# A change to a kernel

A Trainium2 kernel in Tile for eight cores. Each change is traced through the code before it is run; then its result is given, and at the end why.

## The reference

~~~python
import math
import jax, jax.numpy as jnp
from jax import lax
import numpy as np
D_MODEL = 1024
BATCH = 1
SEQ = 512
DEPTH = 1
D_MIX = D_MODEL
HGRN_HEADS = 4
HGRN_HEAD_DIM = 128
D_HGRN = HGRN_HEADS * HGRN_HEAD_DIM
HGRN_CHUNK = 64
TMLP_GROUPS = 4
TMLP_GROUP_DIM = 128
D_TMLP = TMLP_GROUPS * TMLP_GROUP_DIM
TMLP_CHUNK = 128
D_IN = 4 * D_HGRN + 2 * D_TMLP
N_EXPERT_GROUPS = 4
EXPERTS_PER_GROUP = 8
N_EXPERTS = N_EXPERT_GROUPS * EXPERTS_PER_GROUP
TOP_K_IN_GROUP = 2
D_EXPERT = 256
RMS_EPS = 1e-6
LN_EPS = 1e-5
F_FLOOR = 1e-30
kernel_name = "hybrid_hgrn2_tokenmlp_hmoe"
def rmsnorm(x, gain):
    x32 = x.astype(jnp.float32)
    y = x32 * lax.rsqrt(jnp.mean(x32 * x32, axis=-1, keepdims=True) + RMS_EPS)
    return y.astype(x.dtype) * gain
def hgrn2_mixer(q_raw, f_raw, i_raw, g_raw, lower_bound, g_norm):
    B, T, _ = q_raw.shape
    H, K, C = HGRN_HEADS, HGRN_HEAD_DIM, HGRN_CHUNK
    nC = T // C
    q = jax.nn.silu(q_raw.astype(jnp.float32))
    lb = lower_bound.astype(jnp.float32)
    f = lb + (1.0 - lb) * jax.nn.sigmoid(f_raw.astype(jnp.float32))
    log_f = jnp.log(jnp.maximum(f, F_FLOOR))
    k = 1.0 - f
    v = i_raw.astype(jnp.float32)
    def to_chunks(a):
        return a.reshape(B, nC, C, H, K).transpose(1, 0, 3, 2, 4)
    mask = jnp.tril(jnp.ones((C, C), dtype=bool))[:, :, None]
    def step(S, inp):
        qc, kc, vc, lfc = inp
        b = jnp.cumsum(lfc, axis=2)
        inter = jnp.einsum('bhtk,bhkv->bhtv', qc * jnp.exp(b), S)
        diff = b[:, :, :, None, :] - b[:, :, None, :, :]
        decay = jnp.where(mask, jnp.exp(jnp.where(mask, diff, 0.0)), 0.0)
        attn = jnp.einsum('bhtk,bhsk,bhtsk->bhts', qc, kc, decay)
        o = inter + jnp.einsum('bhts,bhsv->bhtv', attn, vc)
        b_end = b[:, :, -1, :]
        S = jnp.exp(b_end)[..., None] * S + jnp.einsum(
            'bhsk,bhsv->bhkv', kc * jnp.exp(b_end[:, :, None, :] - b), vc)
        return S, o
    S0 = jnp.zeros((B, H, K, K), jnp.float32)
    _, o = lax.scan(step, S0, (to_chunks(q), to_chunks(k), to_chunks(v), to_chunks(log_f)))
    o = o.transpose(1, 0, 3, 2, 4).reshape(B, T, H, K)
    o = rmsnorm(o, g_norm.astype(jnp.float32))
    g = jax.nn.silu(g_raw.astype(jnp.float32)).reshape(B, T, H, K)
    return (o * g).reshape(B, T, D_HGRN).astype(q_raw.dtype)
def token_mlp_mixer(u_raw, v_raw, ln_g, ln_b, w_s, b_s):
    B, T, _ = u_raw.shape
    G, Cg, P = TMLP_GROUPS, TMLP_GROUP_DIM, TMLP_CHUNK
    nC = T // P
    u = jax.nn.gelu(u_raw, approximate=False).reshape(B, nC, P, G, Cg)
    v = jax.nn.gelu(v_raw, approximate=False).reshape(B, nC, P, G, Cg)
    v32 = v.astype(jnp.float32)
    mu = jnp.mean(v32, axis=-1, keepdims=True)
    var = jnp.mean(jnp.square(v32 - mu), axis=-1, keepdims=True)
    vn = ((v32 - mu) * lax.rsqrt(var + LN_EPS)).astype(v.dtype)
    vn = vn * ln_g.reshape(G, Cg) + ln_b.reshape(G, Cg)
    w = jnp.where(jnp.tril(jnp.ones((P, P), dtype=bool))[None], w_s, 0.0)
    mixed = jnp.einsum('gts,bnsgc->bntgc', w, vn) + b_s.T[None, None, :, :, None]
    return (u * mixed).reshape(B, T, D_TMLP)
def hierarchical_moe(h, w_router_group, w_router_expert, w_gate, w_up, w_down):
    B, T, D = h.shape
    hf = h.reshape(B * T, D)
    p_group = jax.nn.softmax(jnp.einsum('nd,dg->ng', hf, w_router_group).astype(jnp.float32), axis=-1)
    g_idx = jnp.argmax(p_group, axis=-1)
    p_sel = jnp.max(p_group, axis=-1)
    e_logits = jnp.einsum('nd,de->ne', hf, w_router_expert).astype(jnp.float32)
    e_logits = e_logits.reshape(-1, N_EXPERT_GROUPS, EXPERTS_PER_GROUP)
    in_group = jnp.take_along_axis(e_logits, g_idx[:, None, None], axis=1)[:, 0, :]
    top_vals, top_idx = lax.top_k(in_group, TOP_K_IN_GROUP)
    w_top = p_sel[:, None] * jax.nn.softmax(top_vals, axis=-1)
    e_idx = g_idx[:, None] * EXPERTS_PER_GROUP + top_idx
    combine = jnp.sum(jax.nn.one_hot(e_idx, N_EXPERTS, dtype=jnp.float32) * w_top[..., None], axis=1)
    combine = combine.astype(h.dtype).reshape(B, T, N_EXPERTS)
    def per_sequence(args):
        hb, cb = args
        hid = jax.nn.silu(jnp.einsum('td,edf->tef', hb, w_gate)) * jnp.einsum('td,edf->tef', hb, w_up)
        return jnp.einsum('tef,efd->td', hid * cb[..., None], w_down)
    return lax.map(per_sequence, (h, combine))
def setup_float32(seed: int = 0) -> dict:
    key = jax.random.key(0)
    ks = jax.random.split(key, 20)
    f32 = jnp.float32
    nrm = lambda k, shape, scale: jax.random.normal(k, shape, f32) * scale
    gain = lambda k, shape: 1.0 + 0.05 * jax.random.normal(k, shape, f32)
    P = TMLP_CHUNK
    return {
        "x": jax.random.normal(ks[0], (BATCH, SEQ, D_MODEL), f32),
        "lb_logits": nrm(ks[1], (DEPTH, D_HGRN), 0.5),
        "norm_mix": gain(ks[2], (DEPTH, D_MODEL)),
        "w_in": nrm(ks[3], (DEPTH, D_MODEL, D_IN), D_MODEL ** -0.5),
        "hgrn_norm": gain(ks[4], (DEPTH, HGRN_HEAD_DIM)),
        "tmlp_ln_g": gain(ks[5], (DEPTH, D_TMLP)),
        "tmlp_ln_b": nrm(ks[6], (DEPTH, D_TMLP), 0.02),
        "w_spatial": nrm(ks[7], (DEPTH, TMLP_GROUPS, P, P), 0.5 * P ** -0.5),
        "b_spatial": 1.0 + nrm(ks[8], (DEPTH, TMLP_GROUPS, P), 0.05),
        "w_out": nrm(ks[9], (DEPTH, D_MIX, D_MODEL), D_MIX ** -0.5),
        "norm_ffn": gain(ks[10], (DEPTH, D_MODEL)),
        "w_router_group": nrm(ks[11], (DEPTH, D_MODEL, N_EXPERT_GROUPS), D_MODEL ** -0.5),
        "w_router_expert": nrm(ks[12], (DEPTH, D_MODEL, N_EXPERTS), D_MODEL ** -0.5),
        "w_gate": nrm(ks[13], (DEPTH, N_EXPERTS, D_MODEL, D_EXPERT), D_MODEL ** -0.5),
        "w_up": nrm(ks[14], (DEPTH, N_EXPERTS, D_MODEL, D_EXPERT), D_MODEL ** -0.5),
        "w_down": nrm(ks[15], (DEPTH, N_EXPERTS, D_EXPERT, D_MODEL), D_EXPERT ** -0.5),
        "norm_final": gain(ks[16], (D_MODEL,)),
    }
def reference_float32(x, lb_logits, norm_mix, w_in, hgrn_norm, tmlp_ln_g, tmlp_ln_b, w_spatial, b_spatial,
              w_out, norm_ffn, w_router_group, w_router_expert, w_gate, w_up, w_down, norm_final):
    p = jax.nn.softmax(lb_logits.astype(jnp.float32), axis=0)
    lower_bounds = jnp.cumsum(p, axis=0) - p[0:1]
    splits = [D_HGRN, 2 * D_HGRN, 3 * D_HGRN, 4 * D_HGRN, 4 * D_HGRN + D_TMLP]
    for layer in range(DEPTH):
        h = rmsnorm(x, norm_mix[layer])
        z = jnp.einsum('btd,de->bte', h, w_in[layer])
        q_r, f_r, i_r, g_r, u_r, v_r = jnp.split(z, splits, axis=-1)
        y_hgrn = hgrn2_mixer(q_r, f_r, i_r, g_r, lower_bounds[layer], hgrn_norm[layer])
        y_tmlp = token_mlp_mixer(u_r, v_r, tmlp_ln_g[layer], tmlp_ln_b[layer],
                                 w_spatial[layer], b_spatial[layer])
        y = jnp.concatenate([y_hgrn, y_tmlp], axis=-1)
        x = x + jnp.einsum('bte,ed->btd', y, w_out[layer])
        h = rmsnorm(x, norm_ffn[layer])
        x = x + hierarchical_moe(h, w_router_group[layer], w_router_expert[layer],
                                 w_gate[layer], w_up[layer], w_down[layer])
    return rmsnorm(x, norm_final)
_drawn_inputs = setup_float32
def setup_float32(seed=0):
    import zlib
    import numpy as np
    out = dict(_drawn_inputs(seed))
    spreads = {}
    factors = {'tmlp_ln_g': 2.734, 'tmlp_ln_b': 5.56}
    for name, (base, spread) in spreads.items():
        noise = np.random.default_rng([zlib.crc32(name.encode()), seed]).standard_normal(out[name].shape)
        drawn = base * np.exp(spread * noise) if base else spread * noise
        out[name] = __import__('jax').numpy.asarray(drawn.astype(out[name].dtype))
    for name, factor in factors.items():
        out[name] = (out[name] * factor).astype(out[name].dtype)
    return out
def setup_inputs():
    return {k: jnp.asarray(v).astype(jnp.bfloat16) for k, v in setup_float32(0).items()}
def reference(**inputs):
    out = reference_float32(**{k: v.astype(jnp.float32) for k, v in inputs.items()})
    return jax.tree.map(lambda v: v.astype(jnp.bfloat16), out)
~~~

## The kernel

This version passes the check below. Parts that the changes do not touch are left out, as marked.

~~~python
import numpy as np
import ml_dtypes
import concourse.bass as bass
import concourse.tile as tile
from concourse import mybir
BF = mybir.dt.bfloat16
F32 = mybir.dt.float32
ACT = mybir.ActivationFunctionType
ALU = mybir.AluOpType
AX = mybir.AxisListType
GROUPS = [list(range(8))]
STEP = 64
EPS_RMS = 1e-6
EPS_LN = 1e-5
LOGF_FLOOR = -69.07755278982137
def input_shard_spec():
    s8 = ("core_a", "core_b", "hbm")
    return {
        "w_gate": (None, s8, None, None),
        "w_up": (None, s8, None, None),
        "w_down": (None, s8, None, None),
    }
def _consts():
    P = 128
    cols = []
    off = {}
    def add(name, arr):
        off[name] = sum(c.shape[1] for c in cols)
        cols.append(np.asarray(arr, np.float32).reshape(P, -1))
    i = np.arange(P)
    s, t = i[:, None], i[None, :]
    M = np.zeros((P, 8, P))
    for l in range(7):
        m = 1 << l
        mid = (i // (2 * m)) * 2 * m + m
        right = i >= mid
        q = (s >= mid[None, :]) & (s <= t)
        k = (s > t) & (s < mid[None, :])
        M[:, l, :] = np.where(right[None, :], q, k)
    M[:, 7, :] = s <= t
    add("M", M)
# ... lines 42 to 44 left out
    mask = np.zeros((P, 6, 32))
    sl = (i % 32)[:, None]
    tl = np.arange(32)[None, :]
    for l in range(5):
        m = 1 << l
# ... lines 50 to 52 left out
    add("mask", mask)
    add("bm", (i[:, None] // 32 == i[None, :] // 32))
    add("iota", np.broadcast_to(np.repeat(np.arange(1, 65), 4)[None, :], (P, 256)))
    arr = np.concatenate(cols, 1).astype(ml_dtypes.bfloat16)
    idb = np.eye(P).astype(ml_dtypes.bfloat16)
    f32c = np.concatenate([(s % 64 == t % 64) / 1024.0, np.eye(P)], 1).astype(np.float32)
    return arr, off, idb, f32c
def kernel(tc, ins, outs):
# ... lines 61 to 72 left out
    with es:
        W = es.enter_context(tc.tile_pool(name="W", bufs=1))
        S = es.enter_context(tc.tile_pool(name="S", bufs=1))
        PS = es.enter_context(tc.tile_pool(name="PS", bufs=8, space=bass.MemoryType.PSUM))
# ... lines 77 to 86 left out
        def psum(shape, dt=F32):
            return PS.tile(shape, dt, tag="b", name="b")
# ... lines 89 to 91 left out
        xn = W.tile([128, 4, 1024], BF, name="xn")
        idt = W.tile([128, 128], BF, name="idt")
        cb = W.tile([128, carr.shape[1]], BF, name="cb")
        wA = W.tile([128, 6, 8, 128], BF, name="wA")
        gmb = W.tile([128, 8], BF, name="gmb")
        def load_w(idx, col):
            nc.sync.dma_start(
                out=wA[:, idx], in_=win[:, bass.ds(hd * 128 + col, 128)].rearrange("(p k) c -> p k c", k=8)
            )
        D = nc.sync.dma_start
# ... lines 102 to 105 left out
        FF, II, QQ, GG, UU, VV = range(6)
# ... lines 107 to 110 left out
        jt = W.tile([128, 1], F32, name="jt")
        D(out=jt[:], in_=j_dram[bass.ds(jj, 1), :, :].rearrange("o p f -> p (o f)"))
        load_w(GG, 1536)
        wsn = W.tile([128, 128], BF, name="wsn")
        D(out=wsn[:], in_=ins["w_spatial"][0, bass.ds(hd, 1), :, :].rearrange("o t s -> (o t) s"))
        load_w(VV, 2560)
        lng = W.tile([128, 128], BF, name="lng")
        D(out=lng[:], in_=ins["tmlp_ln_g"][0, bass.ds(hd * 128, 128)].partition_broadcast(128))
        lnb = W.tile([128, 128], BF, name="lnb")
        D(out=lnb[:], in_=ins["tmlp_ln_b"][0, bass.ds(hd * 128, 128)].partition_broadcast(128))
        vb2 = W.tile([128, 2], BF, name="vb2")
# ... lines 122 to 124 left out
        wo = W.tile([128, 8, 1024], BF, name="wo")
        wod = ins["w_out"][0].rearrange("(k p) d -> p k d", p=128)
        cf = W.tile([128, 256], F32, name="cf")
        xo = W.tile([128, 512], BF, name="xo")
        wrg = W.tile([128, 4, 2, 4], BF, name="wrg")
        wre = W.tile([128, 4, 2, 32], BF, name="wre")
        gfc = W.tile([128, 2, 2, 2], BF, name="gfc")
        gf = W.tile([128, 512], BF, name="gf")
        gl = W.tile([128, 512], BF, name="gl")
        D(out=wo[:, 4:8], in_=wod[:, 4:8])
        for dh in range(2):
            D(
                out=xo[dh * 64 : dh * 64 + 64, :],
                in_=xf.rearrange("(c t) d -> c t d", t=128)[:, bass.ds(pid * 16, 16), dh * 512 : dh * 512 + 512],
            )
        D(out=wo[:, 0:4], in_=wod[:, 0:4])
        D(out=cf[:], in_=p_dram[:])
        wg = W.tile([128, 4, 8, 256], BF, name="wg")
# ... lines 143 to 145 left out
        D(out=gfc[:], in_=ins["norm_ffn"][0].rearrange("(h q p b) -> p (h q) b", h=2, q=2, b=2))
        for dh in range(2):
            D(
                out=gf[dh * 64 : dh * 64 + 64, :],
                in_=ins["norm_ffn"][0, dh * 512 : dh * 512 + 512].partition_broadcast(64),
            )
        wu = W.tile([128, 4, 8, 256], BF, name="wu")
        wd = W.tile([128, 2, 2, 2, 4, 256], BF, name="wd")
        wd_in = ins["w_down"][0].rearrange("e (k p) (h q f) -> q k h p e f", p=128, h=2, q=2)
        def load_g(e):
            nc.sync.dma_start(out=wg[:, e], in_=ins["w_gate"][0, e].rearrange("(k p) f -> p k f", p=128))
        def load_u(e):
            nc.sync.dma_start(out=wu[:, e], in_=ins["w_up"][0, e].rearrange("(k p) f -> p k f", p=128))
        def load_e(e):
            load_g(e)
            load_u(e)
        def C(name, n=128):
            return cb[:, off[name] : off[name] + n]
# ... lines 164 to 166 left out
        A = W.tile([128, 2, 128], BF, name="A")
        zero = W.tile([128, 256], BF, name="zero")
        nc.vector.memset(zero[:], 0.0)
        epsr = W.tile([128, 1], F32, name="epsr")
        nc.vector.memset(epsr[:], EPS_RMS)
        mhalf = W.tile([128, 4], F32, name="mhalf")
        nc.gpsimd.memset(mhalf[:], -0.5)
        pwarm = S.tile([128, 4], F32, name="pwarm")
        nc.gpsimd.tensor_tensor(pwarm[:], mhalf[:], mhalf[:], ALU.mult)
        nc.gpsimd.tensor_tensor(pwarm[:], pwarm[:], mhalf[:], ALU.pow)
        def rsq(name, dst, src, scale, eps):
            n = src.shape[-1]
            tmp = S.tile([128, n], F32, name=name)
            nc.vector.tensor_scalar(tmp[:], src, scale, eps, ALU.mult, ALU.add)
            return nc.gpsimd.tensor_tensor(dst, tmp[:], mhalf[:, 0:n], ALU.pow)
        def in_order(*insts):
            for first, then in zip(insts, insts[1:]):
                tc.add_manual_dep(
                    then.ins,
                    first.ins.name,
                    mybir.DependencyInfo(mybir.DependencyClass.NoSync, mybir.DependencyReason.DATA),
                    reason="Pool order",
                )
        def rsq_act(name, dst, src, scale):
            n = src.shape[-1]
            tmp = S.tile([128, n], F32, name=name)
            nc.scalar.activation(out=tmp[:], in_=src, func=ACT.Ln, scale=scale, bias=epsr[:])
            nc.scalar.activation(out=dst, in_=tmp[:], func=ACT.Exp, scale=-0.5)
        def warm(n, dep=None):
            pw = psum([128, 256])
            for i in range(n):
                src = zero[:] if dep is None else dep
                nc.tensor.matmul(
                    pw[:, 0 : src.shape[-1]], lhsT=zero[:, 0:128], rhs=src, start=True, stop=True
                )
        warm(18, zero[:, 0:256])
        gmix = W.tile([128, 8], F32, name="gmix")
        nc.vector.tensor_copy(gmix[:], gmb[:])
        ssq = S.tile([128, 4], F32, name="ssq")
        rst = S.tile([128, 4], F32, name="rst")
        nrst = S.tile([128, 4], F32, name="nrst")
        hrst = S.tile([128, 4], F32, name="hrst")
        junk = S.tile([128, 1024], BF, name="junk")
        QE = S.tile([128, 2, 8, 128], BF, name="QE")
        junk2 = QE[:, 0].rearrange("p l t -> p (l t)")
        xT = S.tile([128, 8, 512], BF, name="xT")
        def xpose(c0):
            for k2 in range(4):
# ... lines 215 to 221 left out
                for kk in range(2):
# ... lines 223 to 226 left out
                    else:
                        nc.vector.tensor_scalar(dst, p[:, kk, :], gmix[:, k : k + 1], None, ALU.mult)
        def rowsq(c0):
            nc.scalar.activation(out=junk[:], in_=xn[:, c0, :], func=ACT.Square, accum_out=ssq[:, c0 : c0 + 1])
            nc.vector.tensor_tensor_reduce(
                junk2, xn[:, c0 + 1, :], xn[:, c0 + 1, :], 1.0, 0.0, ALU.mult, ALU.add, ssq[:, c0 + 1 : c0 + 2]
            )
        def proj(dst, c, idx):
            for k in range(8):
                nc.tensor.matmul(
                    dst, lhsT=xT[:, k, c * 128 : c * 128 + 128], rhs=wA[:, idx, k], start=(k == 0), stop=(k == 7)
                )
        def proj2(c0, idx):
            z = psum([128, 2, 128])
            for ci in range(2):
                proj(z[:, ci], c0 + ci, idx)
            return z
# ... lines 244 to 247 left out
        rsq_act("rs", rst[:], ssq[:], 1.0 / 1024)
        nc.vector.tensor_scalar(nrst[:], rst[:], -1.0, None, ALU.mult)
        nc.gpsimd.tensor_scalar(hrst[:], rst[:], 0.5, None, ALU.mult)
        kb = S.tile([128, 4, 128], BF, name="kb")
        lf = S.tile([128, 4, 128], BF, name="lf")
        vb = S.tile([128, 4, 128], BF, name="vb")
        fe = S.tile([128, 4, 128], F32, name="fe")
        fL = S.tile([128, 4, 128], F32, name="fL")
        fs = S.tile([128, 4, 128], F32, name="fs")
        def fexp(c0, zf):
            for ci in range(2):
                nc.scalar.activation(
                    out=fe[:, c0 + ci], in_=zf[:, ci], func=ACT.Exp, scale=nrst[:, c0 + ci : c0 + ci + 1]
                )
        def vpath(c0, zi):
            for ci in range(2):
                c = c0 + ci
                nc.scalar.activation(out=vb[:, c], in_=zi[:, ci], func=ACT.Copy, scale=rst[:, c : c + 1])
        E = S.tile([128, 2, 8, 128], BF, name="E")
        KE = S.tile([128, 2, 7, 128], BF, name="KE")
        qe = S.tile([128, 2, 128], F32, name="qe")
        qL = S.tile([128, 2, 128], F32, name="qL")
        qb = S.tile([128, 2, 128], BF, name="qb")
        kT = S.tile([128, 2, 128], BF, name="kT")
        qT = S.tile([128, 2, 128], BF, name="qT")
        def flog(c0):
            sl = slice(c0, c0 + 2)
            nc.scalar.activation(out=fL[:, sl], in_=fe[:, sl], func=ACT.Ln, bias=1.0)
        def fmin(c0):
            sl = slice(c0, c0 + 2)
            eng = nc.vector if c0 else nc.gpsimd
            eng.tensor_scalar(fe[:, sl], fe[:, sl], float(2.0**60), None, ALU.min)
        def fsig(c0):
            sl = slice(c0, c0 + 2)
            nc.scalar.activation(out=fs[:, sl], in_=fL[:, sl], func=ACT.Exp, scale=-1.0)
        def flf(c0, zf):
            sl = slice(c0, c0 + 2)
            for ci in range(2):
                c = c0 + ci
                nc.vector.scalar_tensor_tensor(lf[:, c], zf[:, ci], nrst[:, c : c + 1], fL[:, c], ALU.mult, ALU.max)
            nc.vector.tensor_scalar(lf[:, sl], lf[:, sl], -LOGF_FLOOR, None, ALU.min)
        def fk(c0):
            sl = slice(c0, c0 + 2)
            eng = nc.vector if c0 else nc.gpsimd
            eng.tensor_scalar(kb[:, sl], fs[:, sl], -1.0, 1.0, ALU.mult, ALU.add)
        def decay(ci, hf):
            pd = psum([128, 4, 128])
            nc.tensor.matmul(
                pd[:],
                lhsT=lf[:, 2 + ci],
                rhs=cb[:, off["M"] + hf * 512 : off["M"] + hf * 512 + 512],
                start=True,
                stop=True,
            )
            nc.scalar.activation(out=E[:, ci, hf * 4 : hf * 4 + 4], in_=pd[:], func=ACT.Exp, scale=-1.0)
        def ke_mul(ci):
            nc.vector.tensor_mul(KE[:, ci], E[:, ci, 0:7], kT[:, ci].unsqueeze(1).broadcast_to([128, 7, 128]))
        def qe_mul(ci):
            nc.vector.tensor_mul(QE[:, ci], E[:, ci], qT[:, ci].unsqueeze(1).broadcast_to([128, 8, 128]))
# ... lines 307 to 316 left out
        for ci in range(2):
            c = 2 + ci
            nc.scalar.activation(out=qe[:, ci], in_=zq[:, ci], func=ACT.Exp, scale=nrst[:, c : c + 1])
        nc.vector.tensor_scalar(qe[:], qe[:], float(2.0**60), None, ALU.min)
        fsig(2)
        decay(0, 0)
# ... lines 323 to 331 left out
        wT = W.tile([128, 128], BF, name="wT")
        nc.vector.tensor_mul(wT[:], pws[:], C("incl"))
        zi_h = proj2(0, II)
        for ci in range(2):
            c = 2 + ci
            nc.vector.scalar_tensor_tensor(
                qb[:, ci], zq[:, ci], rst[:, c : c + 1], qL[:, ci], ALU.mult, ALU.mult
            )
        nc.vector.tensor_copy(kT[:], pkT[:])
# ... lines 341 to 350 left out
        for l0, l1 in ((0, 4), (4, 7)):
            nc.gpsimd.tensor_tensor(
                KE[:, 1, l0:l1],
                E[:, 1, l0:l1],
                kT[:, 1].unsqueeze(1).broadcast_to([128, l1 - l0, 128]),
                ALU.mult,
            )
        ke_mul(0)
# ... lines 359 to 365 left out
        am = S.tile([128, 2, 6, 32], BF, name="am")
        ad = S.tile([128, 2, 32], BF, name="ad")
        Ab = S.tile([128, 2, 4, 32], BF, name="Ab")
# ... lines 369 to 392 left out
        nc.tensor.matmul(pk[:, 1, :], lhsT=C("suf"), rhs=lf[:, 1], start=True, stop=True)
        nc.tensor.matmul(pk[:, 2, :], lhsT=C("suf"), rhs=lf[:, 2], start=True, stop=True)
        ke = S.tile([128, 3, 128], BF, name="ke")
        nc.scalar.activation(out=ke[:], in_=pk[:], func=ACT.Exp, scale=-1.0)
        nc.scalar.preload_act_table_set("gelu_and_others")
        zg = proj2(2, GG)
        scores(1)
        prs = psum([128, 1])
        nc.tensor.matmul(prs[:], lhsT=wT[:], rhs=C("ones", 1), start=True, stop=True)
        vcol = W.tile([128, 2], F32, name="vcol")
        nc.gpsimd.tensor_copy(vcol[:], vb2[:])
        rs_w = S.tile([128, 1], F32, name="rs_w")
        nc.vector.tensor_copy(rs_w[:], prs[:])
        B2 = S.tile([128, 128], F32, name="B2")
        nc.gpsimd.tensor_scalar(B2[:], lnb[:], rs_w[:], vcol[:, 0:1], ALU.mult, ALU.add)
        kd = S.tile([128, 3, 128], BF, name="kd")
        nc.vector.tensor_mul(kd[:], ke[:], kb[:, 0:3])
        uv = S.tile([128, 2, 2, 128], F32, name="uv")
        def gelu(m, z):
            for ci in range(2):
                nc.scalar.activation(out=uv[:, m, ci], in_=z[:, ci], func=ACT.Gelu, scale=rst[:, 2 + ci : 3 + ci])
        gelu(0, zv)
        pu = psum([128, 2, 128])
        nc.tensor.matmul(pu[:, 0], lhsT=kd[:, 0], rhs=vb[:, 0], start=True, stop=False)
        nc.tensor.matmul(pu[:, 0], lhsT=kd[:, 1], rhs=vb[:, 1], start=False, stop=True)
        nc.tensor.matmul(pu[:, 1], lhsT=kd[:, 2], rhs=vb[:, 2], start=True, stop=True)
        zu = proj2(2, UU)
        warm(5)
        bst = S.tile([128, 2, 6], F32, name="bst")
        mv = S.tile([128, 2, 2], F32, name="mv")
        lnr = S.tile([128, 2], F32, name="lnr")
        vn = S.tile([128, 2, 128], BF, name="vn")
        S0 = S.tile([128, 128], BF, name="S0")
        S1 = S.tile([128, 128], BF, name="S1")
        bend = S.tile([128, 1], F32, name="bend")
        for ci in range(2):
            nc.vector.tensor_mul(am[:, ci], sc[ci][:], C("mask", 192).rearrange("p (l t) -> p l t", t=32))
        for ci in range(2):
            nc.vector.bn_stats(bst[:, ci], uv[:, 0, ci])
        for ci in range(2):
            with nc.allow_low_precision(reason="scores feed a bf16 matmul"):
                nc.vector.tensor_reduce(ad[:, ci], am[:, ci].rearrange("p l t -> p t l"), AX.X, ALU.add)
        for ci in range(2):
            nc.vector.bn_aggr(mv[:, ci], bst[:, ci])
        for ci in range(2):
            nc.vector.tensor_mul(
                Ab[:, ci],
                C("bm").rearrange("p (b t) -> p b t", t=32),
                ad[:, ci].unsqueeze(1).broadcast_to([128, 4, 32]),
            )
        pool_ln = rsq("lnt", lnr[:], mv[:, :, 1], 1.0, EPS_LN)
        nc.vector.tensor_scalar(S0[:], pu[:, 0], jt[:], None, ALU.mult)
        nc.vector.tensor_copy(bend[:], E[:, 0, 7, 127:128])
        for ci in range(2):
            nc.vector.tensor_add(A[:, ci], xc[:, ci], Ab[:, ci].rearrange("p b t -> p (b t)"))
        nc.vector.scalar_tensor_tensor(S1[:], S0[:], bend[:], pu[:, 1], ALU.mult, ALU.add)
        th = S.tile([128, 2, 128], F32, name="th")
        gs_ = S.tile([128, 2, 128], F32, name="gs_")
        for ci in range(2):
            c = 2 + ci
            nc.scalar.activation(out=th[:, ci], in_=zg[:, ci], func=ACT.Tanh, scale=hrst[:, c : c + 1])
            nc.scalar.activation(out=gs_[:, ci], in_=zg[:, ci], func=ACT.Copy, scale=hrst[:, c : c + 1])
        pool_th = nc.gpsimd.tensor_tensor(th[:], th[:], gs_[:], ALU.mult)
        pool_gs = nc.gpsimd.tensor_tensor(gs_[:], th[:], gs_[:], ALU.add)
        ysend = S.tile([128, 2, 256], BF, name="ysend")
        oss = S.tile([128, 2], F32, name="oss")
        orr = S.tile([128, 2], F32, name="orr")
        po = psum([128, 2, 128])
        warm(5)
        for ci in range(2):
            nc.tensor.matmul(po[:, ci], lhsT=QE[:, ci, 7], rhs=(S0 if ci == 0 else S1)[:], start=True, stop=False)
            nc.tensor.matmul(po[:, ci], lhsT=A[:, ci], rhs=vb[:, 2 + ci], start=False, stop=True)
        warm(5)
        gelu(1, zu)
        ulg = S.tile([128, 2, 128], F32, name="ulg")
        uB = S.tile([128, 2, 128], F32, name="uB")
        nc.vector.tensor_tensor(ulg[:], uv[:, 1], lng[:].unsqueeze(1).broadcast_to([128, 2, 128]), ALU.mult)
        for ci in range(2):
            nc.scalar.activation(out=junk[:, 0:128], in_=po[:, ci], func=ACT.Square, accum_out=oss[:, ci : ci + 1])
        for ci in range(2):
            nc.vector.tensor_scalar(
                vn[:, ci], uv[:, 0, ci], mv[:, ci, 0:1], lnr[:, ci : ci + 1], ALU.subtract, ALU.mult
            )
        nc.vector.tensor_tensor(uB[:], uv[:, 1], B2[:].unsqueeze(1).broadcast_to([128, 2, 128]), ALU.mult)
        pool_or = rsq("orq", orr[:], oss[:], 1.0 / 128, EPS_RMS)
        in_order(pool_ln, pool_th, pool_gs, pool_or)
        pm = psum([128, 2, 128])
        nc.tensor.matmul(pm[:], lhsT=wT[:], rhs=vn[:], start=True, stop=True)
        warm(12, vn[:].rearrange("p c f -> p (c f)"))
        ug = S.tile([128, 2, 128], F32, name="ug")
        nc.vector.tensor_mul(ug[:], pm[:], ulg[:])
        nc.vector.tensor_add(ysend[:, :, 128:256], ug[:], uB[:])
        for ci in range(2):
            nc.vector.scalar_tensor_tensor(
                ysend[:, ci, 0:128], po[:, ci], orr[:, ci : ci + 1], gs_[:, ci], ALU.mult, ALU.mult
            )
        warm(6, ysend[:, 0])
        wr32 = W.tile([128, 8, 36], F32, name="wr32")
        gk = gfc[:].rearrange("p h q b -> p (h q b)").unsqueeze(2)
        for t, c0, n in ((wrg, 0, 4), (wre, 4, 32)):
            nc.gpsimd.tensor_tensor(
                wr32[:, :, c0 : c0 + n], t[:].rearrange("p k b c -> p (k b) c"), gk.broadcast_to([128, 8, n]), ALU.mult
            )
        nc.vector.tensor_copy(wu[0:1, 0, 0, 0:1], ysend[0:1, 1, 0:1])
        load_u(0)
        load_e(1)
        recv = S.tile([32, 8, 256], BF, name="recv")
        with tc.collective(replica_groups=GROUPS, shared_outs=[recv[:]], sems=1) as cc:
            (sem,) = cc.sems
            inc = cc.remote_dma_broadcast_einops(
                recv[:], ysend[:], remote_sem=sem, rearrange="R (S a) c f -> S (c a) R f", sizes={"S": 8, "a": 16}
            )
            cc.wait_inc(sem, inc, acquire=[recv[:]])
        nc.scalar.preload_act_table_set("natural_log_exp_and_others")
        yT = S.tile([128, 8, 64], BF, name="yT")
        for half in (1, 0):
            pyt = psum([128, 4, 64], BF)
            for r in range(8):
                h, j = r // 2, r % 2
                nc.tensor.transpose(
                    pyt[:, h, 32 * j : 32 * j + 32], recv[:, r, half * 128 : half * 128 + 128], ident[0:32, 0:32]
                )
            if half:
                nc.scalar.copy(yT[:, 4:8], pyt[:])
            else:
                nc.vector.tensor_scalar(yT[:, 0:4], pyt[:], vcol[:, 1:2], None, ALU.mult)
        x1 = S.tile([128, 512], F32, name="x1")
        s1 = S.tile([128, 2], F32, name="s1")
        x1g = S.tile([128, 512], F32, name="x1g")
        r1 = S.tile([128, 1], F32, name="r1")
        pr1 = psum([128, 1])
        phT = [psum([128, 2, 128]) for _ in range(2)]
        x1T = S.tile([128, 2, 2, 128], F32, name="x1T")
        for q in range(2):
            px = psum([128, 256])
            for i, k in enumerate((4, 5, 6, 7, 0, 1, 2, 3)):
                for dh in range(2):
                    nc.tensor.matmul(
                        px[dh * 64 : dh * 64 + 64, :],
                        lhsT=yT[:, k],
                        rhs=wo[:, k, dh * 512 + q * 256 : dh * 512 + q * 256 + 256],
                        start=(i == 0),
                        stop=(i == 7),
                    )
            qs = slice(256 * q, 256 * q + 256)
            nc.vector.tensor_add(x1[:, qs], px[:], xo[:, qs])
            nc.scalar.activation(out=junk[:, 0:256], in_=x1[:, qs], func=ACT.Square, accum_out=s1[:, q : q + 1])
            nc.gpsimd.tensor_tensor(x1g[:, qs], x1[:, qs], gf[:, qs], ALU.mult)
        for q in range(2):
            for b in range(2):
                nc.tensor.transpose(phT[q][:, b], x1[:, q * 256 + b : q * 256 + 256 : 2], ident32)
            if q == 0:
                nc.vector.tensor_copy(x1T[:, q], phT[q][:])
        for q in range(2):
            nc.tensor.matmul(pr1[:], lhsT=prt, rhs=s1[:, q : q + 1], start=(q == 0), stop=(q == 1))
        rsq_act("r1t", r1[:], pr1[:], 1.0)
        nc.vector.tensor_copy(x1T[:, 1], phT[1][:])
        hb = S.tile([128, 512], BF, name="hb")
        nc.vector.tensor_scalar(hb[:], x1g[:], r1[:], None, ALU.mult)
        plg = psum([64, 36])
        for k in range(8):
            h, q, b = k // 4, (k // 2) % 2, k % 2
            nc.tensor.matmul(
                plg[:], lhsT=x1T[:, q, b, h * 64 : h * 64 + 64], rhs=wr32[:, k], start=(k == 0), stop=(k == 7)
            )
        warm(28, hb[:, 0:256])
        lg = S.tile([64, 36], F32, name="lg")
        nc.vector.tensor_scalar(lg[:], plg[:], r1[0:64], None, ALU.mult)
        mx = S.tile([64, 1], F32, name="mx")
        nc.vector.tensor_reduce(mx[:], lg[:, 0:4], AX.X, ALU.max)
        pen = S.tile([64, 4], F32, name="pen")
        nc.vector.tensor_scalar(pen[:], lg[:, 0:4], mx[:], -1e30, ALU.is_lt, ALU.mult)
        em = S.tile([64, 4, 8], F32, name="em")
        nc.vector.tensor_add(
            em[:], lg[:, 4:36].rearrange("p (g e) -> p g e", e=8), pen[:].unsqueeze(2).broadcast_to([64, 4, 8])
        )
        emf = em[:].rearrange("p g e -> p (g e)")
        t8 = S.tile([64, 8], F32, name="t8")
        nc.vector.max(t8[:], emf)
        nt = S.tile([64, 2], F32, name="nt")
        nc.vector.tensor_scalar(nt[:, 0:1], t8[:, 0:1], -1.0, None, ALU.mult)
        nc.vector.tensor_scalar(nt[:, 1:2], mx[:], -1.0, None, ALU.mult)
        ee = S.tile([64, 32], F32, name="ee")
        nc.scalar.activation(out=ee[:], in_=emf, func=ACT.Exp, bias=nt[:, 0:1])
        ge = S.tile([64, 4], F32, name="ge")
        gs = S.tile([64, 1], F32, name="gs")
        nc.scalar.activation(out=ge[:], in_=lg[:, 0:4], func=ACT.Exp, bias=nt[:, 1:2], accum_out=gs[:])
        sel = S.tile([64, 32], F32, name="sel")
        den = S.tile([64, 1], F32, name="den")
        nc.vector.scalar_tensor_tensor(sel[:], emf, t8[:, 1:2], ee[:], ALU.is_ge, ALU.mult, accum_out=den[:])
        nc.vector.tensor_mul(den[:], den[:], gs[:])
        nc.vector.reciprocal(den[:], den[:])
        comb = S.tile([64, 32], BF, name="comb")
        nc.vector.tensor_scalar(comb[:], sel[:], den[:], None, ALU.mult)
        hall = S.tile([128, 4, 1024], BF, name="hall")
        call = S.tile([128, 4, 32], BF, name="call")
        with tc.collective(replica_groups=GROUPS, shared_outs=[hall[:], call[:]], sems=2) as cc:
            tot = 0
            for dh in range(2):
                tot += cc.remote_dma_broadcast_einops(
                    hall[:, :, dh * 512 : dh * 512 + 512],
                    hb[dh * 64 : dh * 64 + 64, :],
                    remote_sem=cc.sems[0],
                    repeat="R (c a) f -> S (R a) c f",
                    sizes={"c": 4, "a": 16},
                )
            inc = cc.remote_dma_broadcast_einops(
                call[:], comb[:], remote_sem=cc.sems[1], repeat="R (c a) f -> S (R a) c f", sizes={"c": 4, "a": 16}
            )
            cc.wait_inc(cc.sems[1], inc, acquire=[call[:]])
            cc.wait_inc(cc.sems[0], tot, acquire=[hall[:]])
        nc.vector.tensor_copy(wg[0:1, 2, 0, 0:1], call[0:1, 0, 0:1])
        for e in (2, 3):
            load_e(e)
        for q in range(2):
            for h in range(2):
                for k in range(2):
                    nc.sync.dma_start(out=wd[:, q, k, h], in_=wd_in[q, k, h])
        for dh in range(2):
            D(
                out=gl[dh * 64 : dh * 64 + 64, :],
                in_=ins["norm_final"][dh * 512 : dh * 512 + 512].partition_broadcast(64),
            )
        nc.scalar.preload_act_table_set("silu_and_others")
        mk = S.tile([128, 4, 4], BF, name="mk")
        nc.vector.tensor_scalar(mk[:], call[:, :, bass.ds(pid * 4, 4)], 0.0, None, ALU.is_gt)
        pp = psum([128, 4, 4])
        nc.tensor.matmul(pp[:], lhsT=C("incl"), rhs=mk[:], start=True, stop=False, skip_group_check=True)
        for c in range(3):
            nc.tensor.matmul(
                pp[:, c + 1 : 4],
                lhsT=C("ones"),
                rhs=mk[:, c : c + 1, :].broadcast_to([128, 3 - c, 4]),
                start=False,
                stop=(c == 2),
                skip_group_check=True,
            )
        posb = S.tile([128, 4, 4], BF, name="posb")
        nc.vector.tensor_mul(posb[:], pp[:], mk[:])
        pcnt = psum([128, 4])
        for c in range(4):
            nc.tensor.matmul(pcnt[:], lhsT=C("ones"), rhs=mk[:, c], start=(c == 0), stop=(c == 3))
        part = S.tile([128, 4, 2, 2, 256], BF, name="part")
        G = S.tile([128, 4, 64, 4], BF, name="G")
        Gw = S.tile([128, 4, 64, 4], BF, name="Gw")
        iota4 = C("iota", 256).rearrange("p (s e) -> p s e", e=4)
        for c in range(4):
            nc.vector.tensor_tensor(
                G[:, c], iota4, posb[:, c].unsqueeze(1).broadcast_to([128, 64, 4]), ALU.is_equal
            )
        cmax = S.tile([128, 1], F32, name="cmax")
        nc.vector.tensor_reduce(cmax[:], pcnt[:], AX.X, ALU.max)
        cint = S.tile([128, 1], mybir.dt.int32, name="cint")
        nc.vector.tensor_copy(cint[:], cmax[:])
        posf = S.tile([128, 4, 4], F32, name="posf")
        nc.vector.tensor_mul(posf[:], pp[:], mk[:])
        cl = S.tile([128, 4, 4], BF, name="cl")
        nc.vector.tensor_copy(cl[:], call[:, :, bass.ds(pid * 4, 4)])
        for c in range(4):
            nc.vector.tensor_mul(Gw[:, c], G[:, c], cl[:, c].unsqueeze(1).broadcast_to([128, 64, 4]))
        for e4 in range(4):
            nc.vector.tensor_scalar(
                posf[:, :, e4], posf[:, :, e4], STEP / 4 * (e4 + 1) - STEP, None, ALU.add
            )
        px_add = wA[:, 0:4].rearrange("p i k c -> p (i k c)").rearrange("p (c q h f) -> p c q h f", c=4, q=2, h=2)
        x1h, x1l = xT[:, 6], xT[:, 7]
        nc.vector.tensor_copy(x1h, x1[:])
        def clear(c):
            nc.vector.memset(px_add[:, c], 0.0)
        xg = S.tile([128, 8, 256], BF, name="xg")
        for k2 in range(4):
            pg = psum([128, 2, 256])
            for kk in range(2):
                k = 2 * k2 + kk
                for c in range(4):
                    nc.tensor.matmul(
                        pg[:, kk],
                        lhsT=hall[:, c, k * 128 : k * 128 + 128],
                        rhs=G[:, c].rearrange("p s e -> p (s e)"),
                        start=(c == 0),
                        stop=(c == 3),
                    )
            if k2 % 2 == 0:
                nc.scalar.copy(xg[:, 2 * k2 : 2 * k2 + 2], pg[:])
            else:
                nc.vector.tensor_copy(xg[:, 2 * k2 : 2 * k2 + 2], pg[:])
            if k2 == 1:
                nc.vector.tensor_sub(x1l, x1[:], x1h)
                clear(0)
        xge = xg[:].rearrange("p k (s e) -> p k e s", e=4)
        def overflow_step(e):
            G2 = wA[:, 4, 0:2].rearrange("p k c -> p (k c)").rearrange("p (c s) -> p c s", c=4)
            Gw2 = wA[:, 4, 2:4].rearrange("p k c -> p (k c)").rearrange("p (c s) -> p c s", c=4)
            xs2 = wA[0:64, 5].rearrange("p k c -> p (k c)")
            xg2 = xT[:, 0].rearrange("p (k s) -> p k s", k=8)
            gwt2 = xT[0:64, 1].rearrange("p (c t) -> p c t", c=4)
            hs2 = xT[0:64, 2, 0:256]
            hid2 = xT[:, 3, 0:128].rearrange("p (f s) -> p f s", f=2)
            ysl2 = xT[0:64, 4:6]
            sg2 = E[0:64, 0, 0:2].rearrange("p l t -> p (l t)")
            nc.vector.tensor_scalar(posf[:], posf[:], -float(STEP) / 4, None, ALU.add)
            nc.vector.tensor_copy(posb2[:], posf[:, :, bass.ds(e, 1)].rearrange("p c o -> p (c o)"))
            nc.vector.tensor_copy(clb[:], cl[:, :, bass.ds(e, 1)].rearrange("p c o -> p (c o)"))
            nc.vector.tensor_tensor(
                G2,
                iota4[:, :, 0].unsqueeze(1).broadcast_to([128, 4, 64]),
                posb2[:].unsqueeze(2).broadcast_to([128, 4, 64]),
                ALU.is_equal,
            )
            nc.vector.tensor_mul(Gw2, G2, clb[:].unsqueeze(2).broadcast_to([128, 4, 64]))
            for j in range(2):
                pg = psum([128, 512])
                for c in range(4):
                    nc.tensor.matmul(
                        pg[0:64, :],
                        lhsT=G2[:, c],
                        rhs=hall[:, c, 512 * j : 512 * j + 512],
                        start=(c == 0),
                        stop=(c == 3),
                    )
                nc.vector.tensor_copy(xs2[:, 512 * j : 512 * j + 512], pg[0:64, :])
            pxt = psum([128, 8, 64], BF)
            for k in range(8):
                nc.tensor.transpose(pxt[:, k], xs2[:, k * 128 : k * 128 + 128], ident[0:64, 0:64])
            nc.vector.tensor_copy(xg2, pxt[:])
            pgt = psum([128, 4, 128], BF)
            for c in range(4):
                nc.tensor.transpose(pgt[0:64, c], Gw2[:, c], ident)
            nc.vector.tensor_copy(gwt2, pgt[0:64])
            ph = psum([128, 2, 256])
            for mi, wm in enumerate((wg, wu)):
                for k in range(8):
                    nc.tensor.matmul(
                        ph[0:64, mi],
                        lhsT=xg2[:, k],
                        rhs=wm[:, bass.ds(e, 1), k].rearrange("p o m -> p (o m)"),
                        start=(k == 0),
                        stop=(k == 7),
                    )
            nc.scalar.activation(out=sg2, in_=ph[0:64, 0], func=ACT.Silu)
            nc.vector.tensor_mul(hs2, sg2, ph[0:64, 1])
            pht = psum([128, 2, 64], BF)
            for f in range(2):
                nc.tensor.transpose(pht[:, f], hs2[:, f * 128 : f * 128 + 128], ident[0:64, 0:64])
            nc.vector.tensor_copy(hid2, pht[:])
            for q in range(2):
                pys = psum([128, 2, 256])
                for h in range(2):
                    for f in range(2):
                        nc.tensor.matmul(
                            pys[0:64, h],
                            lhsT=hid2[:, f],
                            rhs=wd[:, q, f, h, bass.ds(e, 1)].rearrange("p o m -> p (o m)"),
                            start=(f == 0),
                            stop=(f == 1),
                        )
                nc.vector.tensor_copy(ysl2[:, q], pys[0:64].rearrange("p h m -> p (h m)"))
            for q in range(2):
                for c in range(4):
                    ps = psum([128, 512])
                    nc.tensor.matmul(ps[:], lhsT=gwt2[:, c], rhs=ysl2[:, q], start=True, stop=True)
                    pxs = px_add[:, c, q].rearrange("p h m -> p (h m)")
                    nc.vector.tensor_add(pxs, ps[:], pxs)
        clb = S.tile([128, 4], BF, name="clb")
        posb2 = S.tile([128, 4], BF, name="posb2")
        ov = nc.values_load(
            cint[0:1, 0:1],
            min_val=0,
            max_val=512,
        )
        hid = S.tile([128, 4, 2, 64], BF, name="hid")
        sg = S.tile([128, 4, 2, 64], F32, name="sg")
        gwt = S.tile([128, 2, 4, 128], BF, name="gwt")
        for e in range(4):
            ph = psum([128, 4, 64])
            order = [(mi, f, k) for k in range(8) for mi in range(2) for f in range(2)]
            for i, (mi, f, k) in enumerate(order):
                nc.tensor.matmul(
                    ph[:, mi * 2 + f],
                    lhsT=(wg, wu)[mi][:, e, k, f * 128 : f * 128 + 128],
                    rhs=xge[:, k, e],
                    start=(i == 0),
                    stop=(i == len(order) - 1),
                    skip_group_check=True,
                )
            nc.scalar.activation(out=sg[:, e], in_=ph[:, 0:2], func=ACT.Silu)
            nc.vector.tensor_mul(hid[:, e], sg[:, e], ph[:, 2:4])
            for c in ((1, 2), (3,), (), ())[e]:
                clear(c)
            if e == 0:
                pgt = psum([128, 2, 4, 128], BF)
                for c in range(4):
                    for e4 in range(4):
                        nc.tensor.transpose(
                            pgt[64 * (e4 % 2) : 64 * (e4 % 2) + 64, e4 // 2, c], Gw[:, c, :, e4], ident
                        )
                nc.scalar.copy(gwt[:], pgt[:])
        with tc.If(ov > STEP):
            with tc.For_i(0, (ov - 1) // STEP * 4, 1) as t:
                overflow_step(t % 4)
        ysl = S.tile([128, 2, 2, 2, 256], BF, name="ysl")
        rc3 = S.tile([128, 2, 8, 256], BF, name="rc3")
        s2 = S.tile([128, 2], F32, name="s2")
        x2g = S.tile([128, 2, 256], F32, name="x2g")
# ... lines 797 to 831 left out
        def combine(q):
            pz = psum([128, 256])
            for i, part1 in enumerate((x1h, x1l)):
                nc.tensor.matmul(pz[:], lhsT=ident, rhs=part1[:, 256 * q : 256 * q + 256], start=(i == 0), stop=False)
            for r in range(8):
                nc.tensor.matmul(pz[:], lhsT=ident, rhs=rc3[:, q, r], start=False, stop=(r == 7))
            nc.scalar.activation(out=junk[:, 0:256], in_=pz[:], func=ACT.Square, accum_out=s2[:, q : q + 1])
            nc.vector.tensor_mul(x2g[:, q], pz[:], gl[:, 256 * q : 256 * q + 256])
# ... lines 840 to 847 left out
        scatter(1, 1)
        with tc.collective(replica_groups=GROUPS, shared_outs=[rc3[:]], sems=2) as cc:
            tots = []
            for q in range(2):
                tot = 0
                for h, c0, n in ((0, 0, 4), (1, 0, 4)) if q == 0 else ((0, 0, 4), (1, 0, 2), (1, 2, 2)):
                    p0 = h * 64 + c0 * 16
                    tot += cc.remote_dma_broadcast_einops(
                        rc3[p0 : p0 + n * 16, q],
                        part[:, c0 : c0 + n, q, h],
                        remote_sem=cc.sems[q],
                        rearrange="R (S a) c f -> S (c a) R f",
                        sizes={"S": 8, "a": 16},
                    )
                tots.append(tot)
            for q in range(2):
                cc.wait_inc(cc.sems[q], tots[q], acquire=[rc3[:, q]])
        combine(0)
        combine(1)
# ... lines 867 to 869 left out
        r2 = S.tile([128, 1], F32, name="r2")
        rsq_act("r2q", r2[:], pf[:], 1.0)
        ob = S.tile([128, 512], BF, name="ob")
        nc.vector.tensor_scalar(ob[:], x2g[:].rearrange("p q f -> p (q f)"), r2[:], None, ALU.mult)
        oall = [xn[:, :, dh * 512 : dh * 512 + 512] for dh in range(2)]
        with tc.collective(replica_groups=GROUPS, shared_outs=[xn[:]], sems=2) as cc:
            incs = []
            for dh in range(2):
                incs.append(
                    cc.remote_dma_broadcast_einops(
                        oall[dh],
                        ob[dh * 64 : dh * 64 + 64, :],
                        remote_sem=cc.sems[dh],
                        repeat="R (c a) f -> S (R a) c f",
                        sizes={"c": 4, "a": 16},
                    )
                )
            for dh in range(2):
                cc.wait_inc(cc.sems[dh], incs[dh], acquire=[oall[dh]])
        for dh in range(2):
            nc.sync.dma_start(
                out=out[0][:, dh * 512 : dh * 512 + 512].rearrange("(c p) d -> p c d", p=128), in_=oall[dh]
            )
~~~

## The check

Each version is built for the chip and then run in the instruction-level simulator with its race detector on. The run must end, and the outputs must be finite and agree with the reference within bounds. A version can fail by a data race, a semaphore race, a deadlock, NaN or inf, wrong values, a read of memory that it has not written, or a refusal by the build. The simulator fills memory that was never written with NaN and refuses most reads of bytes that still belong to an earlier tile. Tile gives a tile its slot at its first write; tiles of one tag take their slots in the order in which the code first writes them, while other ready work may be reordered; a deadlock over slots is found when the kernel is built.

## Change 1, to the kernel above

~~~diff
--- before.py
+++ after.py
@@ -580,25 +580,30 @@
         sel = S.tile([64, 32], F32, name="sel")
         den = S.tile([64, 1], F32, name="den")
         nc.vector.scalar_tensor_tensor(sel[:], emf, t8[:, 1:2], ee[:], ALU.is_ge, ALU.mult, accum_out=den[:])
-        nc.vector.tensor_mul(den[:], den[:], gs[:])
         nc.vector.reciprocal(den[:], den[:])
+        nc.vector.reciprocal(gs[:], gs[:])
         comb = S.tile([64, 32], BF, name="comb")
-        nc.vector.tensor_scalar(comb[:], sel[:], den[:], None, ALU.mult)
+        nc.vector.tensor_scalar(comb[:], sel[:], den[:], gs[:], ALU.mult, ALU.mult)
         hall = S.tile([128, 4, 1024], BF, name="hall")
         call = S.tile([128, 4, 32], BF, name="call")
         with tc.collective(replica_groups=GROUPS, shared_outs=[hall[:], call[:]], sems=2) as cc:
             tot = 0
-            for dh in range(2):
+            for dh, f0, n in ((0, 0, 512), (1, 0, 256), (1, 256, 256)):
+                if f0:
+                    inc = cc.remote_dma_broadcast_einops(
+                        call[:],
+                        comb[:],
+                        remote_sem=cc.sems[1],
+                        repeat="R (c a) f -> S (R a) c f",
+                        sizes={"c": 4, "a": 16},
+                    )
                 tot += cc.remote_dma_broadcast_einops(
-                    hall[:, :, dh * 512 : dh * 512 + 512],
-                    hb[dh * 64 : dh * 64 + 64, :],
+                    hall[:, :, dh * 512 + f0 : dh * 512 + f0 + n],
+                    hb[dh * 64 : dh * 64 + 64, f0 : f0 + n],
                     remote_sem=cc.sems[0],
                     repeat="R (c a) f -> S (R a) c f",
                     sizes={"c": 4, "a": 16},
                 )
-            inc = cc.remote_dma_broadcast_einops(
-                call[:], comb[:], remote_sem=cc.sems[1], repeat="R (c a) f -> S (R a) c f", sizes={"c": 4, "a": 16}
-            )
             cc.wait_inc(cc.sems[1], inc, acquire=[call[:]])
             cc.wait_inc(cc.sems[0], tot, acquire=[hall[:]])
         nc.vector.tensor_copy(wg[0:1, 2, 0, 0:1], call[0:1, 0, 0:1])
~~~

### Trace

1. The diff has two hunks' worth of edits, in order.
 - `nc.vector.tensor_mul(den[:], den[:], gs[:])` is removed. `nc.vector.reciprocal(gs[:], gs[:])` is added after the reciprocal of `den`. Buffers: `den` and `gs`, both [64, 1] F32 in pool S.
 - The `comb` write now takes two pointer scalars, `den[:]` and `gs[:]`, with `ALU.mult, ALU.mult`.
 - The broadcast loop becomes three trips over (dh, f0, n), with column pieces of `hall` and `hb`. Semaphore: `cc.sems[0]`.
 - The `comb` broadcast to `call` moves from after the loop into the trip where `f0` is nonzero. Semaphore: `cc.sems[1]`. No PSUM tile, pool tag or new tile is touched.

2. Arithmetic of the weights. Before: comb = sel × 1/(den·gs). After: comb = (sel × 1/den) × 1/gs. `den` is the sum of the two selected exponentials, biased by `nt[:, 0:1]`, which is minus the top value, so den lies between 1 and about 2 without ties. `gs` sums four exponentials biased by minus the group maximum, so it lies between 1 and 4. Neither reciprocal meets zero. In exact arithmetic the two are equal; the fp32 rounding difference is far below the bf16 rounding of `comb`. Which entries of `comb` are nonzero does not change, because that depends on `sel`, so `mk` with `is_gt` 0.0 selects the same experts. No wrong values follow from this.

3. Who writes `gs` before its new read, and does anybody read the old value later? The writer is `nc.scalar.activation(out=ge[:], ..., accum_out=gs[:])`, under the same name, on all 64 partitions. The reciprocal on VectorE reads it across engines; both are tile accesses in Tile, which orders read after write from the access history. The in-place reciprocal is a write over bytes whose former reader, the `tensor_mul`, is gone. The remaining printed reader of `gs` is the `comb` line, which wants the reciprocal. `gs_` is a different tile. Within VectorE the chain `reciprocal(den)`, `reciprocal(gs)`, `tensor_scalar` has two read-after-write pairs. The Trainium skill's VectorE page warns that a [P, 1] scalar from the preceding op can be read stale if no semaphore stands between. Here `gs` is exactly such a scalar. The waits are not written by hand in this code, though: Tile generates them from the recorded dependency on `gs[:]`. This closes.

4. Is the `comb` instruction legal? The input `sel` is [64, 32] F32 in SBUF; the scalars are [64, 1] F32 each, so they share a dtype, which the Trainium skill's scalar-operand page requires of two pointer scalars. All start at partition 0, in one quadrant, so the two-quadrant hang does not arise. The output is BF in SBUF, as before. It is elementwise with no accumulator, so there is no low-precision accumulation to refuse.

5. The loop, by hand.
 - Trip 1: (0, 0, 512). `f0` is 0, the inner block is skipped. Destination `hall[:, :, 0:512]`, source `hb[0:64, 0:512]`.
 - Trip 2: (1, 0, 256). `f0` is 0, skipped. Destination `hall[:, :, 512:768]`, source `hb[64:128, 0:256]`.
 - Trip 3: (1, 256, 256). `f0` is 256: the `call` broadcast is issued and sets `inc`. Then destination `hall[:, :, 768:1024]`, source `hb[64:128, 256:512]`.
 The destination columns are 512 + 256 + 256 = 1024, without gap or overlap. Is the half mapping right? `hb` rows 64 to 127 hold dh = 1, whose 512 columns belong at 512 to 1023; column 256 of `hb` goes to 512 + 256 = 768. It matches.

6. Shapes against the pattern `"R (c a) f -> S (R a) c f"`, c = 4, a = 16. The source has 64 rows = 4 × 16 and f = n. The destination has 128 partitions = 8 cores × 16, 4 chunks and n columns. For n = 256 both sides agree. The rows are 512 B runs in SBUF at offsets that are multiples of 512 B, so element alignment holds. `comb[:]` is [64, 32] to `call` [128, 4, 32], unchanged.

7. Could `inc` be stale at `cc.wait_inc(cc.sems[1], inc, ...)`? The name already holds a value from the `recv` collective, so an unset path would go unseen. Trip 3 always runs and reassigns it before the wait. The block runs once only, so `call` is sent once and `sems[1]` gets one broadcast's increments.

8. Can a wait be met by different increments? `sems[0]` collects three broadcasts and `tot` adds all three returned values; the single wait on it asks for the full sum. An early piece of one transfer and a late one of another cannot make up the sum while any is missing, since the sum needs every increment from every core. `sems[1]` is fed by `call` alone. Intermediate values of `sems[0]` are not waited on. The Trainium skill's warning about two DMAs sharing one semaphore concerns a wait for a partial count; here the wait is for the total.

9. Does the new issue order make a cycle? The last `hall` piece now stands behind the `call` broadcast, which needs `comb`. `comb` comes from `sel`, `den` and `gs`, from `lg`, `plg` and `r1`; none needs `hall` or `call`. Every core issues all four sends before its two waits, as the lines stand, so no core waits on a peer that is itself blocked before sending. The effect is only that the last quarter of `hall` may leave later.

10. Does something after the collective depend on the old order? `call` is acquired by the wait on `sems[1]`, and all of `hall` by the wait on `sems[0]`; both keep their place and arguments. The copy `wg[0:1, 2, 0, 0:1]` from `call` still reads after its acquire. `hall` is read as lhsT in the `pg` matmuls after its acquire of the whole tile. Each source (`hb`, `comb`) has one slot in S and no later writer under its name in the printed lines.

11. Names bound in the new loop: `dh`, `f0`, `n`. `rsq`, `rsq_act`, `warm` and `C` have their own `n`. Later printed loops rebind `dh` before use. The number of remote sends in this collective is four; the later `rc3` collective issues five, two on one semaphore and three on the other. The bytes per send fall with smaller n but the row count does not; the Trainium skill does not give a limit for remote DMAs from which a refusal would follow here. Lines of `scatter`, `down` and `_consts` are left out and not involved.

12. Weighing. The riskiest new access is the split `hall` transfer under one semaphore with the `call` send between; it is closed by `tot +=` over all three trips with `cc.wait_inc(cc.sems[0], tot, acquire=[hall[:]])`, and the column tiling of step 5. The second, `gs` overwritten in place, is closed by the dependency on its accumulator write and its one later reader. No step ended in a fault, so the forecast is a pass, with what remains in builder limits on the extra send.

Verdict before the run: it passes the check (chance of passing: 91 in 100).

### Result

The version passed the check.

## Why change 1 passed

A near version gave wrong values:

~~~text
AssertionError: relative error 8.559360e-01 > 2e-2
assert 0.8559359670167171 < 0.02
~~~

From that version to this one:

~~~diff
--- before.py
+++ after.py
@@ -581,4 +581,6 @@
         den = S.tile([64, 1], F32, name="den")
         nc.vector.scalar_tensor_tensor(sel[:], emf, t8[:, 1:2], ee[:], ALU.is_ge, ALU.mult, accum_out=den[:])
+        nc.vector.reciprocal(den[:], den[:])
+        nc.vector.reciprocal(gs[:], gs[:])
         comb = S.tile([64, 32], BF, name="comb")
         nc.vector.tensor_scalar(comb[:], sel[:], den[:], gs[:], ALU.mult, ALU.mult)
~~~

The place most easily broken is the scale of `comb`. In the reference `w_top` divides by both softmax sums. `den` is the sum of the two selected exponentials and `gs` the sum of four, each biased by its own maximum, so each is at least 1 and no reciprocal meets zero.

The old code multiplied the sums and inverted the product once. The new line multiplies `sel` by `den[:]` and `gs[:]`, which is the same weight only because `nc.vector.reciprocal(den[:], den[:])` and `nc.vector.reciprocal(gs[:], gs[:])` stand before it.

The near version lacks exactly these two lines. It multiplies by the sums, so each weight is too large by (den·gs)², anywhere from above 1 up to 64. The values stay finite and `is_gt` against 0.0 still picks the same experts; only the expert term is misscaled. That fits `relative error 8.559360e-01 > 2e-2`. The rule comes from the reference code.

The split broadcast holds too. The pieces cover 512 + 256 + 256 = 1024 columns, `tot` adds all three returned counts, and readers of `hall` wait for that total. `cc.wait_inc` only declares the gain and holds no engine, and the sends read only `hb` and `comb`, so moving the `call` send makes no cycle of waits.

The trace in hindsight. The forecast was right. Step 2 decided it: it showed that sel × 1/den × 1/gs equals the old product form and that neither sum can be zero. Step 3 closed the in-place overwrite of `gs`, whose only later printed reader wants the reciprocal. Steps 5 and 8 closed the column tiling and the summed count. Step 9 is loose where it puts all four sends before the core's "two waits": `cc.wait_inc` executes no wait, and the later accesses to `call` and `hall` wait; its conclusion that there is no cycle holds. Step 11 left a doubt about builder limits on the extra send; the result settles it for the build and the simulator. Nothing was run on a chip.

To carry over. When one reciprocal of a product is split into two scalar factors, check that every factor is inverted, under its own name, before the multiply, and that no later reader still wants the uninverted value.
